# A change to a kernel

A Trainium2 kernel in raw Bass. Each change is traced through the code before it is run; then its result is given, and at the end why.

## The inputs

From the reference program:

~~~python
D_MODEL = 1024
BATCH = 1
SEQ = 256
DEPTH = 2
CHUNK = 64
GDN_HEADS = 8
GDN_DK = 128
GDN_DV = 128
GDN_CONV = 4
GDN_QK = GDN_HEADS * GDN_DK
GDN_V = GDN_HEADS * GDN_DV
GDN_IN = 2 * GDN_QK + 2 * GDN_V + 2 * GDN_HEADS
GDN_DT_MIN = 1e-3
GDN_DT_MAX = 1e-1
S5_GROUP = 16
S5_GROUPS = D_MODEL // S5_GROUP
S5_STATE = 64
S5_DT_MIN = 1e-3
S5_DT_MAX = 1e-1
D_FF = 11 * D_MODEL // 4
N_EXPERTS = 8
TOP_K = 2
D_FF_EXPERT = D_FF // 2
N_EVEN = (DEPTH + 1) // 2
N_ODD = DEPTH // 2
ALPHA = (2 * DEPTH) ** 0.25
BETA_INIT = (8 * DEPTH) ** -0.25
LN_EPS = 1e-5
NORM_EPS = 1e-6
DEPTH_2 = 1
PLE_DIM = 256
CONV_WIDTH = D_MODEL // 2
CONV_HEADS = 8
CONV_K = 3
SGU_WIDTH = D_MODEL // 2
SGU_HEADS = 8
SGU_HEAD_DIM = SGU_WIDTH // SGU_HEADS
CHUNK_2 = 128
MIX_WIDTH = CONV_WIDTH + SGU_WIDTH
IN_PROJ_WIDTH = 3 * CONV_WIDTH + 2 * SGU_WIDTH
N_GROUPS = 4
EXPERTS_PER_GROUP = 8
TOP_K_INNER = 2
D_EXPERT = D_MODEL // 2
EPS = 1e-6
_drawn_inputs = setup_inputs
def setup_inputs(seed=0):
    out = dict(first_inputs(seed))
    for name, value in second_inputs(seed + 1).items():
        if name != "x":
            out[name + "_2"] = value
    return out
def setup_inputs(seed=0):
    import zlib
    import numpy as np
    out = dict(_drawn_inputs(seed))
    spreads = {}
    factors = {'gdn_norm_g': 2.873,
     's5_lam_re': 8.0,
     's5_b_re': 3.083,
     's5_c_re': 3.142,
     'moe_b_router': 8.0,
     'g_sgu_2': 3.185,
     'b_group_2': 6.615,
     'b_router_2': 3.582,
     'g_ple_2': 7.891}
    for name, (base, spread) in spreads.items():
        noise = np.random.default_rng([zlib.crc32(name.encode()), seed]).standard_normal(out[name].shape)
        drawn = base * np.exp(spread * noise) if base else spread * noise
        out[name] = jnp.asarray(drawn.astype(out[name].dtype))
    for name, factor in factors.items():
        out[name] = (out[name] * factor).astype(out[name].dtype)
    return out
~~~

## The kernel

This version passes the check below. Parts that the changes do not touch are left out, as marked.

~~~python
from contextlib import ExitStack
from typing import NamedTuple
import numpy as np
import concourse.bass as bass
from concourse import mybir
F32 = mybir.dt.float32
F32R = mybir.dt.float32r
I32 = mybir.dt.int32
U32 = mybir.dt.uint32
ALU = mybir.AluOpType
ACT = mybir.ActivationFunctionType
AX = mybir.AxisListType
P = 128
SEQ, D = 256, 1024
HALVES, DC = SEQ // P, D // P
# ... lines 16 to 26 left out
EXPERTS, SLOTS1 = 8, 128
# ... lines 28 to 34 left out
UNIT = 4096
# ... lines 36 to 45 left out
        self.sem, self.n = sem, 0
# ... lines 47 to 50 left out
def program(nc, I, out, upto="all"):
    ctx = ExitStack()
    with ctx:
# ... lines 54 to 56 left out
        def sem(name):
            if name not in sems:
                sems[name] = ctx.enter_context(nc.semaphore(name))
            return sems[name]
# ... lines 61 to 65 left out
        (cum, negm, blk, first64, last64, before, ones, upto_t, blk32, half_mask, lvl4, lvl5,
# ... lines 67 to 71 left out
        psum = ctx.enter_context(nc.psum_tensor("psum", [P, 8, 512], F32))
        bank = [psum[:, i, :] for i in range(8)]
# ... lines 74 to 88 left out
        cs = Carver(small, 0, 56)
        stats = cs(HALVES, 2, 6)
        mv = cs(HALVES, 2)
        rstd = cs(HALVES, 1)
        rtmp = cs(HALVES, 1)
        g_cols = cs(3, DC)
        cs = Carver(front, 0, UNIT - 16 * P)
        w_ba = cs(DC, 16)
        conv_w = cs(QKV, TAPS)
        a_log, dt_bias = cs(HEADS), cs(HEADS)
        norm_g = cs(P)
        ba = cs(HALVES, 16)
        g_t, beta, sp_t, sp_a = (cs(HALVES, HEADS) for _ in range(4))
        rn = cs(HALVES, 2 * HEADS)
        gc, eg, kd_s, kb_s, kbg_s, rq_s = (cs(HALVES, HEADS) for _ in range(6))
        s_scale = cs(2 * HALVES, HEADS)
        oms, of = cs(HALVES, HEADS), cs(HALVES, HEADS)
        conv2_w = cs(CW // P, CONV2_TAPS)
        b_sp = cs(SGU_HEADS)
# ... lines 108 to 113 stand in the diff
        w_r2, b_r2 = cs(DC, GROUPS2 + EXPERTS2), cs(GROUPS2 + EXPERTS2)
        WORK, FFN_R_AT, K0_AT, SPLIT_AT, SPLIT = 30208, 20480, 26944, 9664, 4 * D + 4 * UNIT
        GX_AT = QKV * (2 * SEQ + TAPS - 1) + 2 * D
        GW_AT = GX_AT + D
        with nc.sbuf_tensor("sb_ring", [P, RING, UNIT], F32) as ring, \
                nc.sbuf_tensor("sb_xT", [P, DC, SEQ], F32) as xT, \
                nc.sbuf_tensor("sb_lnp", [P, 2, D], F32) as lnp, \
                nc.sbuf_tensor("sb_work", [P, WORK], F32) as work:
            pass
        ring_r = sb("ring_r", [P, RING, UNIT], F32R)
        xT_r = sb("xT_r", [P, DC, SEQ], F32R)
        lnp_r = sb("lnp_r", [P, 2, D], F32R)
        with nc.sbuf_tensor("sb_below_gw", [P, GW_AT], F32), \
                nc.sbuf_tensor("sb_gw_r", [P, 3, 2 * D], F32R) as gw_r:
            pass
# ... lines 129 to 138 left out
        hid_low = rounded("hid_low", FFN_R_AT + DC * SEQ, DC, SEQ)
        s5_x_low = hid_low
# ... lines 141 to 161 left out
        def bc(ap, axis, n):
            a = ap.unsqueeze(axis)
            shape = list(a.shape)
            shape[axis] = n
            return a.to_broadcast(shape)
# ... lines 167 to 170 left out
        x1_high = xT_r.rearrange("p k t -> p (k t)").rearrange("p (h d) -> p h d", h=HALVES)
# ... lines 172 to 183 left out
        def mm(o, lhsT, rhs, start=True, stop=True, **kw):
            return nc.tensor.matmul(o, lhsT, rhs, start=start, stop=stop, **kw)
        TSTAGE = {0: 0, 1: 1, 2: 2, 4: 3, 5: 4, 6: 5}
        D_S5IN, D_GLU, D_WIN2, D_WOUT2, D_PLE, D_END = 0, 8, 24, 44, 52, 60
        WOUT2_ORDER = ((0, 0), (0, 1), (1, 0), (1, 1), (0, 2), (0, 3), (1, 2), (1, 3))
        def dn_place(p):
            if p < D_GLU:
                return U_S5IN + p // 4, p % 4
            if p < D_WIN2:
                return U_GLU + (p - D_GLU) // 4, p % 4
# ... lines 194 to 199 left out
        def dn_columns(p):
            return p < D_GLU or D_WIN2 <= p < D_WIN2 + 12
        def dn_piece(tile, p):
            u, i = dn_place(p)
            if p < D_GLU:
# ... lines 205 to 207 left out
        def dn_buffer(p):
            t = s5_in_high if p < D_GLU else glu_high if p < D_WIN2 else mix_high if p < D_PLE else ple_high
            return t[:, p % 3, :].rearrange("p (k n) -> p k n", k=DC if dn_columns(p) else 2)
        def dn_high(act, p):
            if p < 3:
                act.wait_ge(sem(f"piece_loaded{p}"), 32)
            else:
                unit_ready(act, dn_place(p)[0])
            if p >= 3:
                act.wait_ge(sem("dense_used"), p - 2)
            act.activation(dn_buffer(p), dn_piece(ring, p), ACT.Copy).then_inc(sem("dense_high"), 1)
        def dn_low(v, p):
            v.wait_ge(sem("dense_high"), p + 1)
            v.tensor_tensor(dn_piece(ring_r, p), dn_piece(ring, p), dn_buffer(p).bitcast(F32), ALU.subtract)\
             .then_inc(sem("dense_low"), 1)
        def dn_columns_tensor(pe, p, o, xh, xlo):
            pe.wait_ge(sem("dense_low"), p + 1)
# ... lines 225 to 230 left out
        def dn_columns_high(pe, p, o, xh):
            pe.wait_ge(sem("dense_low"), p + 1)
# ... lines 233 to 239 left out
        def dn_rows_tensor(pe, p, o, xh, xlo):
            pe.wait_ge(sem("dense_low"), p + 1)
            i = dn_place(p)[1]
            wh_, wl_ = dn_buffer(p), dn_piece(ring_r, p)
            for h in range(HALVES):
                t = slice(h * P, (h + 1) * P)
                for k in range(2):
                    kk = 2 * i + k
                    mm(o[h], xh[:, kk, t], wh_[:, k, :], kk == 0, False)
                    mm(o[h], xlo[:, kk, t], wh_[:, k, :], False, False)
                    ins = mm(o[h], xh[:, kk, t], wl_[:, k, :], False, kk == DC - 1)
            ins.then_inc(sem("dense_used"), 1)
# ... lines 252 to 321 left out
        def turn_half_evacuate(eng, n, gain, dst, h):
            t = TSTAGE[n]
            for q in range(2):
# ... lines 325 to 329 left out
                else:
                    ins = eng.tensor_tensor(o, i, bc(gain[:, 4 * q:4 * q + 4], 2, P), ALU.mult)
# ... lines 332 to 343 left out
        S = cw(HEADS, P)
# ... lines 345 to 401 left out
        xT_flat = xT_r.rearrange("p k t -> p (k t)")
# ... lines 403 to 448 left out
        def gdn_tensor(pe):
# ... lines 450 to 488 left out
            for c, t in enumerate((first64, last64)):
                ins = mm(bank[3][:, 64 + 16 * c:80 + 16 * c], t, g_all)
            ins.then_inc(sem("gates_ps"), 1)
            for G in range(NGRP):
# ... lines 493 to 506 left out
                for i in range(HD):
                    for c, r in enumerate(CH):
                        kk = kT[:, h0 + i, h * P + CHUNK * c:h * P + CHUNK * (c + 1)]
                        mm(bank_own(4 + G % 2)[r, i, :], kk, kk)
                for i in range(HD):
                    for c, r in enumerate(CH):
# ... lines 513 to 563 left out
            for G in range(NGRP):
# ... lines 565 to 573 left out
                for i in range(HD):
                    j = HD * G + i
                    for c, r in enumerate(CH):
# ... lines 577 to 646 left out
        def gdn_scalar(act):
# ... lines 648 to 745 left out
            for h in range(HALVES):
                norm_root(act, 0, h)
                turn_half_evacuate(act, 0, None, xT_r, h)
        def gdn_vector(v):
# ... lines 750 to 772 left out
            dve_link(v, v.tensor_tensor(sp_t[:, :, :], ba[:, :, HEADS:], bc(dt_bias, 1, HALVES), ALU.add))
# ... lines 774 to 786 left out
            v.scalar_tensor_tensor(g_t[:, :, :], sp_t[:, :, :], -1.0, bc(a_log, 1, HALVES), ALU.mult, ALU.mult)\
             .then_inc(sem("gates_vector"), 1)
            v.wait_ge(sem("gates_vector"), 3)
            v.tensor_copy(gBo[:, :, :], bc(g_t.rearrange("p a b -> p (a b)"), 2, CHUNK)).then_inc(sem("gates_vector"), 1)
            v.wait_ge(sem("gates_act"), 4)
            dve_link(v, v.tensor_tensor(kb_s[:, :, :], rn[:, :, HEADS:], beta[:, :, :], ALU.mult))
            v.tensor_copy(kbBo[:, :, :], bc(kb_s.rearrange("p a b -> p (a b)"), 2, CHUNK)).then_inc(sem("gates_vector"), 1)
# ... lines 794 to 803 left out
            def masked(m, G):
# ... lines 805 to 808 left out
                v.tensor_tensor(grp(A_levels[m % 2], G), grp(LTo, G), bc(lvl[m], 1, HD), ALU.mult).then_inc(sem("a_done"), 1)
# ... lines 810 to 834 left out
            for m in range(6):
                for G in range(NGRP):
                    g = NGRP * m + G
                    idb = bc(ident_own, 1, HD)
# ... lines 839 to 874 left out
            for n in range(2 * HALVES):
# ... lines 876 to 884 left out
                for b in range(2):
# ... lines 886 to 888 left out
                    else:
                        v.wait_ge(sem("qs_ps"), 2 * (n - 1) + b + 1)
                        v.tensor_tensor(o_rows[rows, j, :], bank3(2 + b)[rows], bc(eg[rows, h, HD * b:HD * b + HD], 2, P),
# ... lines 892 to 928 left out
            def x_low(h):
                for q in range(2):
                    o = (slice(None), slice(4 * q, 4 * q + 4), slice(h * P, (h + 1) * P))
                    v.wait_ge(sem("xT_ready"), 2 * h + q + 1)
                    v.tensor_tensor(xl[o], bank3(2 * h + q), xT_r[o].bitcast(F32), ALU.subtract).then_inc(sem("xl_ready"), 1)
# ... lines 934 to 943 left out
        def gdn_gpsimd(g):
# ... lines 945 to 948 left out
            for h in range(HALVES):
                g.wait_ge(sem("z_done"), 4 + h + 1)
                z_h = zs[:, h, :].rearrange("p (e d) -> p e d", e=HEADS)
                g.tensor_tensor(z_h, z_h, bc(norm_g, 1, HEADS), ALU.mult).then_inc(sem("zg_done"), 1)
# ... lines 953 to 988 left out
        for b, nch in enumerate(FF_BLOCKS * 2):
# ... lines 990 to 1018 left out
        def ffn_tensor(pe):
            for s, (kind, b, c) in enumerate(FF_ORDER[:FF_LAST]):
# ... lines 1021 to 1034 left out
                else:
# ... lines 1036 to 1038 left out
                    for k in range(DC):
                        mm(o, wh_[:, k, :], xT_r[:, k, :], k == 0, False)
                        mm(o, wl_[:, k, :], xT_r[:, k, :], False, False)
# ... lines 1042 to 1058 left out
        def ffn_scalar(act):
            for s in range(FF_PIECES + 5):
# ... lines 1061 to 1082 left out
                for i, at_ in enumerate((26, 29, 33, 37)):
# ... lines 1084 to 1098 left out
            for p in range(3):
                dn_high(act, D_S5IN + p)
            norm_scalar(act, 1)
            turn_evacuate(act, 1, None, xT_r)
# ... lines 1103 to 1108 left out
        def ffn_vector(v):
# ... lines 1110 to 1125 left out
            for p in range(2):
                dn_low(v, D_S5IN + p)
# ... lines 1128 to 1134 left out
            for h in range(HALVES):
                for q in range(2):
                    o = (slice(None), slice(4 * q, 4 * q + 4), slice(h * P, (h + 1) * P))
                    v.wait_ge(sem("xT_ready"), 4 + 2 * h + q + 1)
                    v.tensor_tensor(s5_x_low[o], bank3(2 * h + q), xT_r[o].bitcast(F32), ALU.subtract)\
                     .then_inc(sem("xl_ready"), 1)
            dn_low(v, D_S5IN + 2)
# ... lines 1142 to 1145 left out
        def s5_prepare(v, s):
# ... lines 1147 to 1150 left out
            def st1(t):
                return bc(t[:, st], 2, 32)
# ... lines 1153 to 1220 left out
            for i, at_ in enumerate((25, 29, 33)):
# ... lines 1222 to 1258 left out
            def turn(m, lo, hi, part, first=0, n=PAIRS):
                i, a, o = slice(first, first + n), slice(lo, hi), slice(m + lo, m + hi)
                tmp = work[:, s5_tmp_at:s5_tmp_at + n * (hi - lo)].rearrange("p (a m) -> p a m", a=n)
                p_r, p_i = bc(pw_r[:, i], 2, hi - lo), bc(pw_i[:, i], 2, hi - lo)
                if part == 0:
                    half_product(v, cosT[:, i, o], cosT[:, i, a], p_r, sinT[:, i, a], p_i, tmp, ALU.subtract)
                else:
                    half_product(v, sinT[:, i, o], cosT[:, i, a], p_i, sinT[:, i, a], p_r, tmp, ALU.add)
            for at_, m in ((27, 2), (31, 4), (35, 8)):
                if s == at_:
                    square()
                    turn(m, 0, m, 0)
                if s == at_ + 1:
                    turn(m, 0, m, 1)
            if s == 37:
                square()
            if s in (38, 39):
                turn(16, 0, 16, s - 38)
            if s == 40:
                square()
# ... lines 1279 to 1284 stand in the diff
        k_own = [ft(D).rearrange("p (z c) -> p z c", z=DC)] + [lnp[:, i, :].rearrange("p (z c) -> p z c", z=DC) for i in range(2)]
        d_diag = spare[:, 3 * D:4 * D].rearrange("p (z c) -> p z c", z=DC)
        dec_rows = [early[:, i:i + PQ, :].rearrange("p a (b t) -> p (a b) t", t=NSTEP) for i in (0, 10)]
        GLU_AT = 26112
        glu_s = work[:, GLU_AT:GLU_AT + D].rearrange("p (h n) -> p h n", h=HALVES)
        glu_t = work[:, GLU_AT + D:GLU_AT + D + 512]
        sums_T = work[:, SPLIT_AT:SPLIT_AT + DC * SEQ].rearrange("p (k t) -> p k t", k=DC)
        centred = work[:, XN_AT:XN_AT + 2 * D].rearrange("p (h d) -> p h d", h=HALVES)
        def s5_in():
            return psum[:, 2:2 + PQ, 0:2 * NSTEP].rearrange("p i (r t) -> p i r t", r=2)
        y_all = work[:, y_at:y_at + STEP * 2 * D].rearrange("p (n r a c) -> p n r a c", n=STEP, r=2, a=PAIRS)
        own_all = psum[:, 6:8, 0:DC // 2 * (STEP - 1) * 32].rearrange("p b (q n c) -> p b q n c", q=DC // 2, n=STEP - 1)
        def own_step(pe):
            for q in range(DC):
                for part, b in enumerate((bbar_r, bbar_i)):
                    for i in range(PQ):
                        ins = mm(own_all[32 * i:32 * i + 32, q // 4, q % 4, :, :], b[:, PQ * q + i, :],
                                 y_all[:, 0:STEP - 1, part, PQ * q + i, :], part == 0, part == 1, skip_group_check=True)
            ins.then_inc(sem("k0_ps"), 1)
        def s5_tensor(pe):
            def projected(c):
                if c >= 2:
                    pe.wait_ge(sem("s5_u_done"), c - 1)
                dn_columns_tensor(pe, D_S5IN + c, bank[c % 2][:, 0:SEQ], xT_r, s5_x_low)
            def driven(q):
                pe.wait_ge(sem("s5_u_done"), q + 1)
                if q >= 1:
                    pe.wait_ge(sem("s5_pre"), q)
                for ri in range(2):
                    for s in range(STEP):
                        for i in range(PQ):
                            r = slice(32 * i, 32 * i + 32)
                            ins = mm(s5_in()[:, i, ri, :],
                                     bt[r, q, 2 * s + ri, :], uT[r, q, s::STEP], s == 0, s == STEP - 1)
                ins.then_inc(sem("s5_in_ps"), 1)
            def read_out(z):
                if z == 0:
                    pe.wait_ge(sem("k0_done"), PQ * (STEP - 1))
                    pe.wait_ge(sem("s5_pool"), 5)
                if z >= 2:
                    pe.wait_ge(sem("s5_gelu"), 2 * (z - 1))
                yb = bank[6 + z % 2][:, 0:SEQ].rearrange("p (n s) -> p n s", s=STEP)
                u = uT[:, z, :].rearrange("p (n s) -> p n s", s=STEP)
                mm(yb[:, :, STEP - 1], d_diag[:, z, :], u[:, :, STEP - 1], True, False, skip_group_check=True)
                for n in range(STEP - 1):
                    mm(yb[:, :, n:STEP - 1], k_own[n][:, z, :], u[:, :, 0:STEP - 1 - n], False, False, skip_group_check=True)
                pe.wait_ge(sem("s5_post"), z + 1)
                for part, y in enumerate((y_re, y_im)):
                    hh = rotb[z % 2][:, 4 + part, :, :]
                    for i in range(PQ):
                        mm(yb[32 * i:32 * i + 32, :, STEP - 1], y[0][:, PQ * z + i, :], hh[:, i, :], False, part == 1,
                           skip_group_check=True)
                    for n in range(STEP - 1):
                        for i in range(PQ):
                            ins = mm(yb[32 * i:32 * i + 32, 1:, n], y[n + 1][:, PQ * z + i, :], hh[:, i, 0:NSTEP - 1], False, part == 1,
                                     skip_group_check=True)
                ins.then_inc(sem("s5_y_ps"), 1)
            pe.wait_ge(sem("xl_ready"), 4 + 1)
            dn_columns_high(pe, D_S5IN, bank[0][:, 0:SEQ], xT_r)
            pe.wait_ge(sem("xl_ready"), 8)
            dn_columns_rest(pe, D_S5IN, bank[0][:, 0:SEQ], s5_x_low)
            for q in range(3):
                projected(2 * q + 1)
                driven(q)
                projected(2 * q + 2)
            projected(DC - 1)
# ... lines 1351 to 1362 stand in the diff
                    ins = pe.transpose(bank[2 * q + h][:, c * P:(c + 1) * P],
                                       xres[:, h, 512 * q + c * P:512 * q + (c + 1) * P], ident)
                ins.then_inc(sem("turned"), 1)
            def logits(h, q):
                pe.wait_ge(sem("xT_ready"), 4 * TSTAGE[2] + 2 * q + h + 1)
                for k in range(4 * q, 4 * q + 4):
                    ins = mm(bank[h][:, 0:EXPERTS], sums_T[:, k, h * P:(h + 1) * P], w_ln[:, 0, k, :], k == 0, k == DC - 1)
                if q == 1:
                    ins.then_inc(sem("logits_ps"), 1)
            def last_rows(h):
                t = slice(h * P, (h + 1) * P)
                for i in range(1, 4):
                    p = D_GLU + 12 + i
                    if h == 0:
                        pe.wait_ge(sem("dense_low"), p + 1)
                    wh_, wl_ = dn_buffer(p), dn_piece(ring_r, p)
                    for k in range(2):
                        kk = 2 * i + k
                        mm(bank[6 + h][:, :], xT_r[:, kk, t], wh_[:, k, :], False, False)
# ... lines 1382 to 1393 stand in the diff
            last_rows(1)
            turned(0, 1)
            logits(0, 0)
            logits(1, 0)
            logits(0, 1)
            turned(1, 1)
            logits(1, 1)
            awake(6, 4)
        def s5_scalar(act):
            act.wait_ge(sem("xl_ready"), 8)
            def decay_row(z):
                if z >= 2:
                    act.wait_ge(sem("s5_scan"), z - 1)
                for r in range(2):
                    act.activation(dec_rows[z % 2][:, PQ * r:PQ * (r + 1), 1:], bc(decay4[:, PQ * z:PQ * (z + 1)], 2, NSTEP - 1),
                                   ACT.Copy).then_inc(sem("dec_ready"), 1)
            def own_blocks(n):
                for i in range(PQ):
                    r = slice(32 * i, 32 * i + 32)
                    act.activation(k_own[n][r, :, r].rearrange("p (b q) c -> p b q c", b=2), own_all[r, :, :, n, :], ACT.Copy)\
                       .then_inc(sem("k0_done"), 1)
            for c in range(DC):
                if c in (1, 2):
                    decay_row(c - 1)
                if c == 3:
                    act.wait_ge(sem("k0_ps"), 1)
                    act.wait_ge(sem("s5_pool"), 4)
                if c >= 3 and c - 3 < STEP - 1:
                    own_blocks(c - 3)
                if c + 3 < DC:
                    dn_high(act, D_S5IN + c + 3)
# ... lines 1425 to 1437 stand in the diff
            load_norm(act, 2)
            for p in range(D_GLU + 3, D_GLU + 8):
                dn_high(act, p)
            def gate(j, h):
                act.wait_ge(sem("dense_used"), D_GLU + (8, 14 + 2 * h)[j])
                if j > 0:
                    act.wait_ge(sem("glu_done"), h + 1)
                act.activation(glu_s[:, h, :], bank[4 * j + 2 + h][:, :], ACT.Sigmoid).then_inc(sem("glu_sig"), 1)
            def evacuated(h, q):
                act.wait_ge(sem("turned"), 4 * TSTAGE[2] + 2 * q + h + 1)
                act.activation(sums_T[:, 4 * q:4 * q + 4, h * P:(h + 1) * P], bank3(2 * q + h), ACT.Copy).then_inc(sem("xT_ready"), 1)
            for p in range(D_GLU + 8, D_GLU + 11):
                dn_high(act, p)
            gate(0, 0)
            gate(0, 1)
            for p in range(D_GLU + 11, D_WIN2):
                dn_high(act, p)
# ... lines 1455 to 1458 left out
            gate(1, 1)
            evacuated(0, 1)
            norm_root(act, 2, 0)
            evacuated(1, 1)
            norm_root(act, 2, 1)
            split_high(act, 0, 1)
        def s5_gpsimd(g):
            for t in dec_rows:
                g.memset(t[:, :, 0:1], 0.0).then_inc(sem("s5_pool"), 1)
            g.wait_ge(sem("k0_ps"), 1)
            g.memset(k_own[0], 0.0).then_inc(sem("s5_pool"), 1)
            g.wait_ge(sem("rows_normed"), rows_at(1) + 4)
            g.memset(lnp[:, :, :], 0.0).then_inc(sem("s5_pool"), 1)
            for z in range(DC):
                g.tensor_scalar(d_diag[:, z, :], ident, s5_d[:, z:z + 1], None, ALU.mult).then_inc(sem("d_made"), 1)
# ... lines 1474 to 1479 stand in the diff
            def turned_in(q):
                B = rotb[q % 2]
                drive = s5_in().rearrange("p i r t -> p r i t")
                v.wait_ge(sem("s5_in_ps"), q + 1)
                if q >= 2:
                    v.wait_ge(sem("s5_out"), q - 1)
                v.tensor_tensor(B[:, 0:2], drive, turning(cosT, q), ALU.mult)
                v.tensor_tensor(B[:, 2:4], drive, turning(sinT, q), ALU.mult).then_inc(sem("s5_pre"), 1)
            def summed(z):
                B = rotb[z % 2]
                v.wait_ge(sem("s5_pre"), z + 1)
                v.tensor_tensor(B[:, 0], B[:, 0], B[:, 3], ALU.add)
                v.tensor_tensor(B[:, 1], B[:, 1], B[:, 2], ALU.subtract).then_inc(sem("s5_turned"), 1)
            def scanned(z):
                B = rotb[z % 2]
                v.wait_ge(sem("s5_turned"), z + 1)
                v.wait_ge(sem("s5_pool"), 2)
                v.wait_ge(sem("dec_ready"), 2 * (z + 1))
                v.tensor_tensor_scan(B[:, 2:4].rearrange("p r i t -> p (r i t)"), dec_rows[z % 2].rearrange("p a t -> p (a t)"),
                                     B[:, 0:2].rearrange("p r i t -> p (r i t)"), 0.0, ALU.mult, ALU.add).then_inc(sem("s5_scan"), 1)
            def turned_out(z):
                B = rotb[z % 2]
                v.wait_ge(sem("s5_scan"), z + 1)
                if z >= 2:
                    v.wait_ge(sem("s5_y_ps"), z - 1)
                v.tensor_tensor(B[:, 4:6], B[:, 2:4], turning(cosT, z), ALU.mult)
                v.tensor_tensor(B[:, 6:8], B[:, 2:4], turning(sinT, z), ALU.mult).then_inc(sem("s5_out"), 1)
            def out_summed(z):
                B = rotb[z % 2]
                v.wait_ge(sem("s5_out"), z + 1)
# ... lines 1510 to 1519 stand in the diff
                for c in (2 * q + 4, 2 * q + 5):
                    if c < DC:
                        dn_low(v, D_S5IN + c)
                if q >= 2:
                    out_summed(q - 2)
                if 1 <= q <= DC:
                    summed(q - 1)
                if q >= 4:
                    hid_split(v, q - 4)
# ... lines 1529 to 1541 stand in the diff
                v.tensor_tensor(glu_t, glu_s[:, h, :], bank[4 * j + h][:, :], ALU.mult).then_inc(sem("glu_done"), 1)
                v.wait_ge(sem("glu_done"), 2 * j + h + 1)
                xs = xres[:, h, 512 * j:512 * j + 512]
                v.scalar_tensor_tensor(xs, xs, ALPHA, glu_t, ALU.mult, ALU.add).then_inc(sem("glu_summed"), 1)
            def moments(j, h):
                v.wait_ge(sem("glu_summed"), 2 * j + h + 1)
                ins = v.bn_stats(stats[:, h, j, :], xres[:, h, 512 * j:512 * j + 512])
                if j == 1:
                    row_moments(v, 2, h, ins)
            for h in range(HALVES):
                summed(0, h)
                moments(0, h)
                for p in ((D_GLU + 11, D_GLU + 12), (D_GLU + 13, D_GLU + 14, D_GLU + 15))[h]:
                    dn_low(v, p)
            split_low(v, 0, 0)
# ... lines 1557 to 1574 left out
        def hid_split(v, z):
            v.wait_ge(sem("s5_gelu"), 2 * z + 2)
            v.tensor_tensor(hid_low[:, z, :], s5_hid[:, z, :], xT_r[:, z, :].bitcast(F32), ALU.subtract)\
             .then_inc(sem("hid_split"), 1)
# ... lines 1579 to 1601 left out
        mask1, comb1 = ew(HALVES, EXPERTS), ew(HALVES, EXPERTS)
        rank1 = ew(EXPERTS + 1, HALVES)
        gate1 = ew(EXPERTS + 1, HALVES)
# ... lines 1605 to 1608 left out
        def rank_tensor(pe, n, mask, ne):
            pe.wait_ge(sem("mask_ready"), 2 * n + 1)
            mm(bank[0][:, 0:ne], before, mask[:, 0, :])
            mm(bank[0][:, ne:2 * ne], ones, mask[:, 0, :], True, False)
            mm(bank[0][:, ne:2 * ne], before, mask[:, 1, :], False, True)
            mm(bank[1][:, 0:ne], ones, mask[:, 0, :], True, False)
            mm(bank[1][:, 0:ne], ones, mask[:, 1, :], False, True).then_inc(sem("rank_ps"), 1)
# ... lines 1616 to 1654 left out
        LAST_EXPERT = EXPERTS - 1
        def m1_pe_names(e):
# ... lines 1657 to 1659 left out
            if e == EXPERTS:
# ... lines 1661 to 1665 left out
        def m1_act_names(e):
# ... lines 1667 to 1669 left out
            if e == EXPERTS:
# ... lines 1671 to 1673 left out
        def m1_dve_names(e):
# ... lines 1675 to 1677 left out
            if e == EXPERTS:
# ... lines 1679 to 1682 left out
        def m1_counts(names_of):
            table, n = {}, 0
            for e in range(-1, EXPERTS + 1):
# ... lines 1686 to 1715 left out
        def moe1_tensor(pe):
            rank_tensor(pe, 0, mask1, EXPERTS)
# ... lines 1718 to 1726 left out
            def combine(last=False):
                for i in (0, 2, 1, 3) if last else range(4):
                    if last:
                        pe.wait_ge(dved, M1_DVE[EXPERTS, f"ol{i % 2}"])
# ... lines 1731 to 1793 left out
            for e in range(EXPERTS):
# ... lines 1795 to 1849 left out
        def moe1_scalar(act):
# ... lines 1851 to 1858 left out
            def outputs(e):
                if e < EXPERTS:
                    act.wait_ge(ped, M1_PE[e - 1, "d2b"])
                for i in range(2):
                    if e == EXPERTS:
# ... lines 1864 to 1887 left out
            for e in range(EXPERTS):
# ... lines 1889 to 1918 left out
            outputs(EXPERTS)
# ... lines 1920 to 1929 left out
        def moe1_vector(v):
# ... lines 1931 to 1937 left out
            for h in range(HALVES):
                v.wait_ge(sem("logits_ps"), h + 1)
                ins = v.scalar_tensor_tensor(lg[:, h, 0:EXPERTS], sums_ln[:, 0, :], mv[:, h, 0:1], bank[h][:, 0:EXPERTS], ALU.mult, ALU.add)
            dve_link(v, ins)
            for h in range(HALVES):
                v.wait_ge(sem("rstd_ready"), 2 * 2 + h + 1)
                ins = v.scalar_tensor_tensor(lgE[:, h, :], lg[:, h, 0:EXPERTS], rstd[:, h, :], sums_ln[:, 1, :], ALU.mult, ALU.add)
# ... lines 1945 to 1953 left out
            rank_vector(v, 0, EXPERTS, mask1)
            dve_link(v, v.tensor_scalar(rank1[:, 0:EXPERTS, :].rearrange("p e h -> p h e"), mask1[:, :, :], 1.0, None, ALU.subtract))
# ... lines 1956 to 1972 left out
            def combined(e, *parts):
                for i in parts:
# ... lines 1975 to 1992 left out
            def weighted():
# ... lines 1994 to 1997 left out
                v.tensor_copy(gate1[:, 0:EXPERTS, :].rearrange("p e h -> p h e"), comb1[:, :, :]).then_inc(sem("mask_ready"), 1)
                flags_vector(v, EXPERTS, ((0, SLOTS1),))
# ... lines 2000 to 2007 left out
            for e in range(EXPERTS):
# ... lines 2009 to 2041 left out
            outputs(EXPERTS)
            combined(EXPERTS, 0, 2, 1, 3)
            v.wait_ge(step, M1_DVE[EXPERTS, "c3"])
# ... lines 2045 to 2273 left out
        def moe2_vector(v):
# ... lines 2275 to 2287 left out
            dve_link(v, v.tensor_tensor(ohG[:, :, :], bc(iota[:, 0:GROUPS2], 1, HALVES),
# ... lines 2289 to 2355 left out
        OVER_EXPERTS = (EXPERTS, EXPERTS2, EXPERTS2)
# ... lines 2357 to 2367 left out
        def overflow_sync(sp, n):
            with sp.If(over_flag(sp, n) == 1):
                loaded = sem(f"over_loaded{n}")
                if n == 0:
                    with sp.Fori(0, EXPERTS) as it:
# ... lines 2373 to 2396 left out
        def overflow_body_tensor(pe, n):
            nb, x = len(OVER_BLOCKS[n]), OVER_X[n]
            step = sem(f"over_step{n}")
            with pe.Fori(0, OVER_EXPERTS[n]) as it:
# ... lines 2401 to 2409 left out
                for b, nch in enumerate(OVER_BLOCKS[n]):
# ... lines 2411 to 2436 left out
        def overflow_scalar(act, n):
            nb = len(OVER_BLOCKS[n])
            step = sem(f"over_step{n}")
            with act.If(over_flag(act, n) == 1):
                with act.Fori(0, OVER_EXPERTS[n]) as it:
# ... lines 2442 to 2449 left out
                    for b, nch in enumerate(OVER_BLOCKS[n]):
# ... lines 2451 to 2459 left out
        def overflow_vector(v, n, flag=None):
# ... lines 2461 to 2463 left out
            with v.If((over_flag(v, n) if flag is None else flag) == 1):
                v.tensor_scalar(iota_over, iota, float(OVER_FIRST[n] + 1), None, ALU.add).then_inc(step, 1)
                with v.Fori(0, OVER_EXPERTS[n]) as it:
# ... lines 2467 to 2473 left out
                    for b, nch in enumerate(OVER_BLOCKS[n]):
# ... lines 2475 to 2510 left out
        def x2_round(act, n):
            t = TSTAGE[n]
            for h in range(HALVES):
                for q in range(2):
                    o = (slice(None), slice(4 * q, 4 * q + 4), slice(h * P, (h + 1) * P))
                    act.wait_ge(sem("xT_ready"), 4 * t + 2 * h + q + 1)
                    act.activation(xT_r[o], x2_whole[o], ACT.Copy).then_inc(sem("x_rounded"), 1)
        def x2_split(v, n, *halves):
            m = 0 if n == 4 else 1
            for h in halves or range(HALVES):
                for q in range(2):
                    o = (slice(None), slice(4 * q, 4 * q + 4), slice(h * P, (h + 1) * P))
                    v.wait_ge(sem("x_rounded"), 10 * m + 2 * h + q + 1)
                    v.tensor_tensor(x2_low[o], x2_whole[o], xT_r[o].bitcast(F32), ALU.subtract).then_inc(sem("x_split"), 1)
        def mix2_tensor(pe):
            pe.wait_ge(sem("x_split"), 4)
            dn_columns_rest(pe, D_WIN2, bank[0][:, 0:SEQ], x2_low)
            for j in range(3):
                for c in range(1 if j == 0 else 0, NC2):
                    dn_columns_tensor(pe, D_WIN2 + NC2 * j + c, bank[2 * j + c // 2][:, SEQ * (c % 2):SEQ * (c % 2) + SEQ],
                                      xT_r, x2_low)
                if j == 0:
                    pe.wait_ge(sem("mix2_operand"), HALVES)
                    for h in range(HALVES):
                        ins = mm(bank[6][:, h * P:(h + 1) * P], ones, r_diag[:, h, :])
                    ins.then_inc(sem("side_ps"), 1)
            for j in range(2):
# ... lines 2538 to 2542 left out
                for i in range(4):
                    dn_rows_tensor(pe, D_WIN2 + 12 + 4 * j + i, o, xT_r, x2_low)
# ... lines 2545 to 2560 left out
            for p, (j, i) in enumerate(WOUT2_ORDER):
# ... lines 2562 to 2568 left out
                if p < 6:
                    dn_rows_tensor(pe, D_WOUT2 + p, (bank[4 + 2 * j][:, :], bank[5 + 2 * j][:, :]), y2_high, y2_low)
            def last_rows(h):
                t = slice(h * P, (h + 1) * P)
                for p in (6, 7):
                    if h == 0:
                        pe.wait_ge(sem("dense_low"), D_WOUT2 + p + 1)
# ... lines 2576 to 2610 left out
        def mix2_scalar(act):
            mix2_loads(act)
            for c in range(NC2):
                dn_high(act, D_WIN2 + 3 + c)
# ... lines 2615 to 2618 left out
            for p in range(D_WIN2 + 7, D_WIN2 + 17):
                dn_high(act, p)
# ... lines 2621 to 2623 left out
            dn_high(act, D_WIN2 + 17)
            dn_high(act, D_WIN2 + 18)
            for j in range(2):
# ... lines 2627 to 2630 left out
                if j == 0:
                    for p in (D_WIN2 + 19, D_WOUT2, D_WOUT2 + 1):
                        dn_high(act, p)
# ... lines 2634 to 2636 left out
            for p in range(D_WOUT2 + 2, D_WOUT2 + 6):
                dn_high(act, p)
# ... lines 2639 to 2641 left out
            for p in range(D_WOUT2 + 6, D_PLE):
                dn_high(act, p)
            norm_scalar(act, 5)
        def mix2_vector(v):
            for h in range(HALVES):
                row_sums(v, 4, xres, h)
            dn_low(v, D_WIN2 + 3)
# ... lines 2649 to 2653 left out
            v.tensor_tensor(wsT[:, :, :], wsT[:, :, :], bc(upto_t, 1, SGU_HEADS), ALU.mult).then_inc(sem("mix2_operand"), 1)
            for p in range(D_WIN2 + 4, D_WIN2 + 8):
                dn_low(v, p)
# ... lines 2657 to 2660 left out
            for c in range(NC2):
                dn_low(v, D_WIN2 + 8 + c)
# ... lines 2663 to 2669 left out
            for c in range(NC2):
                dn_low(v, D_WIN2 + 12 + c)
# ... lines 2672 to 2679 left out
            dn_low(v, D_WIN2 + 16)
# ... lines 2681 to 2683 left out
            for p in (D_WIN2 + 17, D_WIN2 + 18, D_WIN2 + 19, D_WOUT2, D_WOUT2 + 1):
                dn_low(v, p)
# ... lines 2686 to 2695 left out
            dn_low(v, D_WOUT2 + 2)
            for h in range(HALVES):
                v.wait_ge(sem("mixed_ps"), h + 1)
                o = vg[:, h, :].rearrange("p (e d) -> p e d", e=SGU_HEADS)
                dve_link(v, v.tensor_tensor(o, bank[2 + h][:, :].rearrange("p (e d) -> p e d", e=SGU_HEADS), bc(b_sp, 2, SD), ALU.add))
                v.tensor_tensor(vg[:, h, :], vg[:, h, :], ug[:, h, :], ALU.mult).then_inc(sem("ysgu_done"), 1)
            for p in range(D_WOUT2 + 3, D_WOUT2 + 6):
                dn_low(v, p)
# ... lines 2704 to 2707 left out
            for p in range(D_WOUT2 + 6, D_PLE):
                dn_low(v, p)
# ... lines 2710 to 2716 left out
            def evacuated(h, q):
                v.wait_ge(sem("turned"), 4 * TSTAGE[5] + 2 * q + h + 1)
                v.tensor_tensor(xT[:, 4 * q:4 * q + 4, h * P:(h + 1) * P], bank3(4 + 2 * q + h),
                                bc(g_cols[:, 1, 4 * q:4 * q + 4], 2, P), ALU.mult).then_inc(sem("xT_ready"), 1)
# ... lines 2721 to 2754 left out
        def sums_evacuate(v):
            for m, i in enumerate(QUARTERS):
                v.wait_ge(sem("turned"), 4 * TSTAGE[6] + m + 1)
                v.tensor_tensor(quarter(ple_whole, i), combine_bank(i).rearrange("p (c t) -> p c t", c=4),
                                bc(g_cols[:, 2, 4 * (i % 2):4 * (i % 2) + 4], 2, P), ALU.mult).then_inc(sem("xT_ready"), 1)
        def sums_round(act):
            for m, i in enumerate(QUARTERS):
                act.wait_ge(sem("xT_ready"), 4 * TSTAGE[6] + m + 1)
                act.activation(quarter(xT_r, i), quarter(ple_whole, i), ACT.Copy).then_inc(sem("x_rounded"), 1)
        def sums_split(v):
            for m, i in enumerate(QUARTERS):
                v.wait_ge(sem("x_rounded"), 10 + m + 1)
                v.tensor_tensor(quarter(ple_low, i), quarter(ple_whole, i), quarter(xT_r, i).bitcast(F32), ALU.subtract)\
                 .then_inc(sem("x_split"), 1)
        def ple_tensor(pe):
            pe.wait_ge(sem("x_split"), 14)
            for p in range(5):
                j = p // 4
                dn_rows_tensor(pe, D_PLE + p, (bank[4 + 2 * j][:, :], bank[5 + 2 * j][:, :]), xT_r, ple_low)
            for h in range(HALVES):
                t = slice(h * P, (h + 1) * P)
                for i in range(1, 4):
                    p = D_PLE + 4 + i
                    if h == 0:
                        pe.wait_ge(sem("dense_low"), p + 1)
                    wh_, wl_ = dn_buffer(p), dn_piece(ring_r, p)
                    for k in range(2):
                        kk = 2 * i + k
                        mm(bank[6 + h][:, :], xT_r[:, kk, t], wh_[:, k, :], False, False)
                        mm(bank[6 + h][:, :], ple_low[:, kk, t], wh_[:, k, :], False, False)
                        ins = mm(bank[6 + h][:, :], xT_r[:, kk, t], wl_[:, k, :], False, kk == DC - 1)
                ins.then_inc(sem("dense_used"), 1)
        PLE_MULS = (1, 3, 5, 6)
        def ple_scalar(act):
            late_loads(act)
            dn_high(act, D_PLE + 3)
# ... lines 2791 to 2798 left out
            for p in range(D_PLE + 4, D_END - 1):
                dn_high(act, p)
            gate(0)
            gate(1)
            dn_high(act, D_END - 1)
# ... lines 2804 to 2816 left out
        def ple_vector(v):
            v.wait_ge(sem("dense_low"), D_PLE + 2)
            dn_low(v, D_PLE + 2)
            for h in range(HALVES):
                row_sums(v, 6, xres, h)
            for p in range(D_PLE + 3, D_END - 1):
                dn_low(v, p)
            v.wait_ge(sem("side_kept"), 2 + 4)
            for i in range(4):
                j, h = i // 2, i % 2
                if i == 1:
                    dn_low(v, D_END - 1)
# ... lines 2829 to 2844 left out
        LAST = {"gdn": 1, "ffn": 2, "s5": 3, "moe1": 4, "mix2": 5, "moe2": 6, "all": 7}[upto]
        STORES = 2 * HALVES if LAST == 7 else HALVES
        block = ctx.enter_context(nc.Block())
        @block.sync
        def _(sp):
# ... lines 2850 to 2854 left out
            def released(u):
# ... lines 2856 to 2868 left out
                elif u < U_MOE1:
                    sp.wait_ge(sem("dense_used"), D_GLU + 4 * (u - U_GLU + 1))
# ... lines 2871 to 2890 left out
            for name, dst in (("w_r1", w_r1), ("b_r1", b_r1), ("w_r2", w_r2), ("b_r2", b_r2), ("ln_cols", ln_cols)):
                sp.dma_start(dst, I[name]).then_inc(sem("router_loaded"), 16)
# ... lines 2893 to 2897 left out
            if LAST >= 2:
# ... lines 2899 to 2910 left out
            if LAST >= 3:
# ... lines 2912 to 2922 left out
            if LAST >= 4:
# ... lines 2924 to 2932 left out
                for e in range(EXPERTS):
# ... lines 2934 to 2943 left out
            if LAST >= 5:
# ... lines 2945 to 2949 left out
            if LAST >= 6:
# ... lines 2951 to 2969 left out
            if LAST >= 7:
# ... lines 2971 to 2974 left out
            nst = {1: 0, 2: 1, 3: 2, 4: 4, 5: 5, 6: 6, 7: 7}[LAST]
            src = xn if LAST == 7 else xres
            if LAST == 7:
                for h in range(HALVES):
                    sp.wait_ge(sem("ple_sig"), 5 + h)
                    sp.dma_start(out[h, :, 0:512], xn[:, h, 0:512]).then_inc(sem("stored"), 16)
                for h in range(HALVES):
                    sp.wait_ge(sem("rows_normed"), rows_at(7) + h + 1)
                    sp.dma_start(out[h, :, 512:], xn[:, h, 512:]).then_inc(sem("stored"), 16)
            for h in range(HALVES if LAST < 7 else 0):
                sp.wait_ge(sem("rows_normed"), rows_at(nst) + 2 * h + 2)
                sp.dma_start(out[h], src[:, h, :]).then_inc(sem("stored"), 16)
            sp.wait_ge(sem("stored"), 16 * STORES)
        @block.tensor
        def _(pe):
            gdn_tensor(pe)
            turn_tensor(pe, 0, xres)
            phase_end(pe, 1)
            awake(8, 4)
# ... lines 2994 to 2999 stand in the diff
                turn_half(pe, 1, xres, 1)
                pe.wait_ge(sem("xT_ready"), 4 * (TSTAGE[1] + 1))
            if LAST >= 3:
                s5_tensor(pe)
            if LAST >= 4:
                moe1_tensor(pe)
                overflow_tensor(pe, 0)
                awake(24, 0)
                turn_half(pe, 4, xres, 0)
                turn_half(pe, 4, xres, 1)
                pe.wait_ge(sem("xT_ready"), 4 * (TSTAGE[4] + 1) - 2)
                awake(6, 0)
                pe.wait_ge(sem("x_rounded"), 4)
                dn_columns_high(pe, D_WIN2, bank[0][:, 0:SEQ], xT_r)
                phase_end(pe, 4)
            if LAST >= 5:
                mix2_tensor(pe)
            if LAST >= 6:
                moe2_tensor(pe)
                sums_tensor(pe)
            if LAST >= 7:
                ple_tensor(pe)
        @block.scalar
        def _(act):
            gdn_scalar(act)
            phase_end(act, 1)
            if LAST >= 2:
                ffn_scalar(act)
            if LAST >= 3:
                s5_scalar(act)
            if LAST >= 4:
                moe1_scalar(act)
                overflow_scalar(act, 0)
                for p in range(D_WIN2, D_WIN2 + 3):
                    dn_high(act, p)
# ... lines 3035 to 3037 left out
            if LAST >= 5:
                mix2_scalar(act)
            if LAST >= 6:
                moe2_scalar(act)
                overflow_scalar(act, 1)
                for p in range(D_PLE, D_PLE + 2):
                    dn_high(act, p)
                sums_round(act)
                dn_high(act, D_PLE + 2)
            if LAST >= 7:
                ple_scalar(act)
        @block.vector
        def _(v):
            gdn_vector(v)
            phase_end(v, 1)
            if LAST >= 2:
                ffn_vector(v)
            if LAST >= 3:
                s5_vector(v)
            if LAST >= 4:
# ... lines 3058 to 3060 left out
                    row_sums(v, 3, xres, h)
                for h in range(HALVES):
                    norm_half(v, 3, xres, xres, h)
                turn_evacuate(v, 4, g_cols[:, 0, :], x2_whole)
                x2_split(v, 4)
                phase_end(v, 4)
            if LAST >= 5:
                mix2_vector(v)
            if LAST >= 6:
                overflow_vector(v, 1, moe2_vector(v))
                sums_evacuate(v)
                sums_split(v)
            if LAST >= 7:
                ple_vector(v)
        @block.gpsimd
# ... lines 3076 to 3081 stand in the diff
                for p in range(D_WIN2, D_WIN2 + 3):
                    dn_low(g, p)
                phase_end(g, 4)
            if LAST >= 6:
                for p in range(D_PLE, D_PLE + 2):
                    dn_low(g, p)
            if LAST >= 7:
                ple_gpsimd(g)
def kernel(**inputs):
    import concourse.bacc as _bacc
    from concourse.bass_utils import run_bass_kernel_spmd as _run
    arrays = layouts(inputs)
    nc = _bacc.Bacc("TRN2", target_bir_lowering=False, num_devices=1, dynamic_dma_scratch_size=512)
    I = {name: nc.dram_tensor(name, a.shape, F32, kind="ExternalInput").ap() for name, a in arrays.items()}
    out = nc.dram_tensor("out", (HALVES, P, D), F32, kind="ExternalOutput").ap()
# ... lines 3097 to 3117 left out
def layouts(inp):
# ... lines 3119 to 3137 left out
    A["ln_cols"] = np.stack([chunkcols(inp[n][1, 0]) for n in ("ln_g", "ln_b")], axis=1)
# ... lines 3139 to 3160 left out
    A["w_r1"], A["b_r1"] = kchunks(inp["moe_w_router"][0]), rep(inp["moe_b_router"][0])
# ... lines 3162 to 3192 left out
    exps = [blocks(inp["moe_w1"][0, e], inp["moe_w3"][0, e], inp["moe_w2"][0, e]) for e in range(EXPERTS)]
# ... lines 3194 to 3201 left out
~~~

## The check

Each version is built for the chip and then run in the instruction-level simulator with its race detector on. The run must end, and the outputs must be finite and agree with the reference within bounds. A version can fail by a data race, a semaphore race, a deadlock, NaN or inf, wrong values, a read of memory that it has not written, or a refusal by the build. The simulator fills memory that was never written with NaN and refuses most reads of bytes that still belong to an earlier tile.

## Change 1, to the kernel above

~~~diff
--- before.py
+++ after.py
@@ -108,6 +108,7 @@
         s5_d = cs(DC)
         ln_cols = cs(2, DC)
         w_ln = cs(2, DC, EXPERTS)
+        w_ln_sum = cs(2, 4, EXPERTS)
         sums_ln = cs(2, EXPERTS)
         idx_u = sb("idx_u", [P, HALVES, 8], U32)
         w_r1, b_r1 = cs(DC, EXPERTS), cs(EXPERTS)
@@ -1279,6 +1280,22 @@
             for i in range(4):
                 if s == 41 + i:
                     turn(32, 16 * (i // 2), 16 * (i // 2) + 16, i % 2)
+        def router_sums_gpsimd(g):
+            g.wait_ge(sem("router_loaded"), 80)
+            for m in range(2):
+                g.tensor_tensor(w_ln[:, m, :, :], w_r1, bc(ln_cols[:, m, :], 2, EXPERTS), ALU.mult).then_inc(sem("ln_scaled"), 1)
+            for i, n in enumerate((4, 2, 1)):
+                g.wait_ge(sem("ln_scaled"), 2 + i)
+                parts = (w_ln, w_ln_sum)[i > 0]
+                g.tensor_tensor(w_ln_sum[:, :, 0:n, :], parts[:, :, 0:n, :], parts[:, :, n:2 * n, :], ALU.add).then_inc(sem("ln_scaled"), 1)
+        def router_sums_tensor(pe):
+            pe.wait_ge(sem("ln_scaled"), 5)
+            mm(bank[4][:, 512 - 2 * EXPERTS:512].rearrange("p (m e) -> p m e", m=2), ones, w_ln_sum[:, :, 0, :]).then_inc(sem("k0_ps"), 1)
+        def router_sums_vector(v):
+            ps = bank[4][:, 512 - 2 * EXPERTS:512].rearrange("p (m e) -> p m e", m=2)
+            v.wait_ge(sem("k0_ps"), 2)
+            v.tensor_scalar(sums_ln[:, 0, :], ps[:, 0, :], -1.0, None, ALU.mult)
+            v.tensor_tensor(sums_ln[:, 1, :], ps[:, 1, :], b_r1, ALU.add).then_inc(sem("ln_scaled"), 1)
         ft = Carver(work, s5_tmp_at, WORK)
         PQ = PAIRS // DC
         rotb = [ft(8, PQ, NSTEP) for _ in range(2)]
@@ -1351,12 +1368,15 @@
             for q in range(3, DC):
                 driven(q)
                 read_out(q - 3)
-            pe.wait_ge(sem("ln_scaled"), 1)
-            for m in range(2):
-                for k in range(DC):
-                    mm(bank[0][:, EXPERTS * m:EXPERTS * (m + 1)], ones, w_ln[:, m, k, :], k == 0, k == DC - 1)
-            for z in range(DC - 3, DC):
-                read_out(z)
+            def glu_rows(j, i):
+                pe.wait_ge(sem("hid_split"), 2 * i + 2)
+                dn_rows_tensor(pe, D_GLU + 4 * j + i, (bank[2 * j][:, :], bank[2 * j + 1][:, :]), xT_r, hid_low)
+            read_out(DC - 3)
+            read_out(DC - 2)
+            pe.wait_ge(sem("ln_scaled"), 6)
+            glu_rows(0, 0)
+            glu_rows(0, 1)
+            read_out(DC - 1)
             def turned(h, q):
                 pe.wait_ge(sem("glu_summed"), 2 * q + h + 1)
                 for c in range(4):
@@ -1382,12 +1402,9 @@
                         mm(bank[6 + h][:, :], hid_low[:, kk, t], wh_[:, k, :], False, False)
                         ins = mm(bank[6 + h][:, :], xT_r[:, kk, t], wl_[:, k, :], False, kk == DC - 1)
                 ins.then_inc(sem("dense_used"), 1 + h)
-            pe.wait_ge(sem("s5_gelu"), 2 * DC)
-            pe.wait_ge(sem("ln_scaled"), 2)
             for j in range(4):
-                for i in range(4 if j < 3 else 1):
-                    pe.wait_ge(sem("hid_split"), 2 * i + 2)
-                    dn_rows_tensor(pe, D_GLU + 4 * j + i, (bank[2 * j][:, :], bank[2 * j + 1][:, :]), xT_r, hid_low)
+                for i in range(2 if j == 0 else 0, 4 if j < 3 else 1):
+                    glu_rows(j, i)
             last_rows(0)
             turned(0, 0)
             turned(1, 0)
@@ -1425,13 +1442,15 @@
                 act.wait_ge(sem("dense_used"), D_S5IN + c + 1)
                 act.activation(uT[:, c, :], bank[c % 2][:, 0:SEQ], ACT.Copy).then_inc(sem("s5_u_done"), 1)
             for q in range(DC):
-                if q == DC - 1:
-                    act.wait_ge(sem("s5_in_ps"), DC)
-                    for i in range(3):
-                        dn_high(act, D_GLU + i)
-                act.wait_ge(sem("s5_y_ps"), q + 1)
                 if q + 2 < DC:
                     decay_row(q + 2)
+                if q == DC - 3:
+                    act.wait_ge(sem("s5_in_ps"), DC)
+                    for i in range(2):
+                        dn_high(act, D_GLU + i)
+                if q == DC - 1:
+                    dn_high(act, D_GLU + 2)
+                act.wait_ge(sem("s5_y_ps"), q + 1)
                 y = bank[6 + q % 2][:, 0:SEQ]
                 act.activation(xT_r[:, q, :], y, ACT.Gelu).then_inc(sem("s5_gelu"), 1)
                 act.activation(s5_hid[:, q, :], y, ACT.Gelu).then_inc(sem("s5_gelu"), 1)
@@ -1474,6 +1493,8 @@
             g.wait_ge(sem("d_made"), DC)
             g.wait_ge(sem("k0_done"), PQ)
             g.tensor_tensor(k_own[0], k_own[0], d_diag, ALU.add).then_inc(sem("s5_pool"), 1)
+            dn_low(g, D_GLU)
+            dn_low(g, D_GLU + 1)
         def s5_vector(v):
             def turning(t, q):
                 return bc(t[:, PQ * q:PQ * (q + 1), :], 1, 2)
@@ -1510,10 +1531,7 @@
                 v.tensor_tensor(B[:, 4], B[:, 4], B[:, 7], ALU.subtract)
                 v.tensor_tensor(B[:, 5], B[:, 5], B[:, 6], ALU.add).then_inc(sem("s5_post"), 1)
             dn_low(v, D_S5IN + 3)
-            v.wait_ge(sem("router_loaded"), 80)
-            for m in range(2):
-                ins = v.tensor_tensor(w_ln[:, m, :, :], w_r1, bc(ln_cols[:, m, :], 2, EXPERTS), ALU.mult)
-            ins.then_inc(sem("ln_scaled"), 1)
+            router_sums_vector(v)
             for q in range(DC + 2):
                 if q < DC:
                     turned_in(q)
@@ -1529,13 +1547,11 @@
                 if 1 <= q <= DC:
                     scanned(q - 1)
                     turned_out(q - 1)
+            v.wait_ge(sem("dense_low"), D_GLU + 2)
+            dn_low(v, D_GLU + 2)
             hid_split(v, DC - 2)
-            dn_low(v, D_GLU)
-            v.tensor_scalar(sums_ln[:, 0, :], bank[0][:, 0:EXPERTS], -1.0, None, ALU.mult)
-            v.tensor_tensor(sums_ln[:, 1, :], bank[0][:, EXPERTS:2 * EXPERTS], b_r1, ALU.add).then_inc(sem("ln_scaled"), 1)
-            dn_low(v, D_GLU + 1)
             hid_split(v, DC - 1)
-            for p in range(D_GLU + 2, D_GLU + 11):
+            for p in range(D_GLU + 3, D_GLU + 11):
                 dn_low(v, p)
             def summed(j, h):
                 v.wait_ge(sem("glu_sig"), 2 * j + h + 1)
@@ -2994,6 +3010,7 @@
             if LAST >= 2:
                 ffn_tensor(pe)
                 own_step(pe)
+                router_sums_tensor(pe)
                 awake(16, 4)
                 turn_half(pe, 1, xres, 0)
                 awake(6, 4)
@@ -3076,6 +3093,8 @@
         def _(g):
             gdn_gpsimd(g)
             phase_end(g, 1)
+            if LAST >= 2:
+                router_sums_gpsimd(g)
             if LAST >= 3:
                 s5_gpsimd(g)
             if LAST >= 4:
~~~

### Trace

1. Hunks in order.
- `w_ln_sum = cs(2, 4, EXPERTS)`: 64 more floats in the `front` carver.
- `router_sums_gpsimd/tensor/vector`: router sums move to GpSimd, one matmul into `bank[4][:, 496:512]`, two VectorE reads of it; semaphores `ln_scaled`, `k0_ps`.
- `s5_tensor`: the bank 0 sums go; `glu_rows(0,0)` and `(0,1)` (banks 0, 1) run before `read_out(7)`; the `s5_gelu` 16 wait goes.
- `s5_scalar`: `decay_row(q + 2)` precedes the `s5_y_ps` wait; pieces 8 and 9 are rounded at q = 5, piece 10 at q = 7.
- `s5_gpsimd`: `dn_low` for pieces 8 and 9.
- `s5_vector`: calls `router_sums_vector`; waits `dense_low` 10; does pieces 10 onward.
- Block bodies call the new functions.

2. Space. `front` has 4096 - 2048 = 2048 floats. The printed carvings come to roughly 1240 with `w_r2` at 288 + 36, so 64 more fit.

3. GpSimd tree. `router_loaded` 80 is five DMAs of 16, the full count. Two products raise `ln_scaled` to 2. Trip i = 0 waits 2 and writes four chunks from `w_ln[0:4] + w_ln[4:8]`; i = 1 waits 3 and folds 4 to 2; i = 2 waits 4 and folds 2 to 1, reaching 5. The in-place output has the same index as its first input, and the second input is disjoint. TensorE waits 5, VectorE brings 6. All operands are in SBUF. Values equal the sum over eight chunks, and `ones` finishes it over partitions.

4. `k0_ps`: `own_step` raises it to 1, the router matmul to 2. Could a waiter for 1 be met by the wrong one? Matmuls complete in program order on TensorE, so 1 is always `own_step`. VectorE waits 2.

5. In the S5 phase `dense_low` now has two writers. Could GpSimd's increment stand in for piece 7's? Piece 8's `dn_low(g, D_GLU)` needs `dense_high` 9. ScalarE first passes `act.wait_ge(sem("s5_in_ps"), DC)`, which needs `driven(7)`, hence `s5_u_done` 8, hence piece 7 projected after `dense_low` 8. So GpSimd's counts are 9 and 10, and VectorE's `v.wait_ge(sem("dense_low"), D_GLU + 2)` holds piece 11's count behind them. An instruction on GpSimd completes when all eight cores have, so 9 precedes 10.

6. Deadlock? ScalarE at q = 5 waits `s5_in_ps` 8. TensorE issues `driven(7)` before `read_out(4)`, and q = 4 has already waited `s5_y_ps` 5, so it is met. `decay_row(7)` at q = 5 waits `s5_scan` 6; scan 5 belongs to VectorE's trip 6, whose `hid_split(2)` needs `s5_gelu` 6, already given. `decay_row(z)` also protects its buffer: `s5_scan` z - 1 covers scan z - 2.
TensorE's `glu_rows(0,1)` needs `hid_split` 4 (VectorE trip 7, `s5_gelu` 8) and `dense_low` 10 (GpSimd, past `s5_pool` 5, which `read_out(0)` needed already). VectorE's `turned_out(7)` needs `s5_y_ps` 6, from `read_out(5)`, before the GLU rows. `out_summed(7)` comes in trip 9, ahead of the `dense_low` wait. `read_out(7)` can proceed.

7. GLU banks. Banks 0 and 1 last held projections 6 and 7, whose ScalarE evacuation gave `s5_u_done` 8, awaited by `driven(7)`. For j = 1 (banks 2, 3) and j = 3 (banks 6, 7), does the removed `s5_gelu` 16 wait leave a gap? `glu_rows(0,3)` waits `hid_split` 8, and `hid_split(7)` waits `s5_gelu` 16. That closes it. `glu_high`'s placement is left out, so its earlier writes cannot be judged against other residents of those bytes.

8. Bank 4. The matmul writes columns 496 to 511. `awake(16, 4)` and `awake(6, 4)` follow; `awake` is left out, and its second argument may be a bank. VectorE reads only after its `xT_ready` waits for both halves. The second half's transposes follow both `awake` calls on TensorE, so those are complete by then. Whether `awake` covers columns 496 onward is not printed.

9. What next writes bank 4? `s5_in()` is `psum[:, 2:2 + PQ, 0:2 * NSTEP]`. `own_all` with three `k_own` blocks gives STEP 4, so NSTEP 64 and 128 columns; PQ is 4 from the 32-row blocks. So `driven(q)` writes banks 2 to 5, and i = 2 writes bank 4, columns 0 to 127. Bytes do not overlap the sums. The Trainium skill's PSUM page, however, states that TensorE writing and VectorE reading one bank and quadrant at once is an error even at disjoint columns, with wrong data read, and asks for semaphores by bank.

10. Is the read ordered before `driven(0)`? On TensorE the chain is `xl_ready` 8, piece 0, `projected(1)` with `dense_low` 2, then `driven(0)` with `pe.wait_ge(sem("s5_u_done"), q + 1)`, that is 1; `s5_pre` applies only for q >= 1. On ScalarE, trip c = 0 does `dn_high` of piece 3 after `dense_used` 1, then copies `uT` and gives `s5_u_done` 1. None of these waits on VectorE past `xl_ready` 8 and `dense_low` 2.
On VectorE, after `xl_ready` 8 come `dn_low` of piece 2, some left-out lines, `dn_low(v, D_S5IN + 3)` (needs `dense_high` 4), then the two bank 4 reads. The first thing TensorE awaits that follows these reads is `dense_low` or `s5_pre` from later work: `driven(1)` waits `s5_pre` 1, and `ln_scaled` 6 comes only before the GLU rows. `projected(2)` is issued after `driven(0)`. So nothing orders the reads against `driven(0)`.

11. Can they meet in time? From `dense_used` 1, ScalarE rounds 1024 elements in about 1 µs, VectorE subtracts 1024 fp32 in over 1 µs and then reads. TensorE meanwhile runs the projection of piece 1 at 256 columns per matmul, a couple of microseconds, then `driven(0)`. The two arrive at bank 4 at about the same time, all 128 partitions of it being touched.

12. Neighbours. `logits` reads `w_ln` after TensorE's `ln_scaled` 6. `sums_ln` is read later on VectorE only.

13. Weighing. Waits, counts and values close. The fault met first is the unordered bank 4 pair: the reads in `router_sums_vector` against `driven(0)`. Doubt remains over whether the detector flags disjoint columns of one bank when the accesses do not overlap in time. The forecast is a data race by PSUM bank conflict.

Verdict before the run: it fails with a data race (chance of passing: 36 in 100).

### Result

The version failed with a data race.

~~~text
PsumBankConflict: PSUM bank conflict (core 0): PE WRITE(psum) and the earlier DVE READ(psum) both use PSUM bank 4, partitions 0-31, and nothing orders them: the earlier instruction is DVE instruction #655 and engine PE is only synchronized with DVE instructions through #651.
Prior Instruction I-13759 : DVE TensorTensor out=[dt.float32@sb_front_set+900:[[4096, 128], [1, 8]]] in=[dt.float32@psum_set+2552:[[4096, 128], [1, 8]], dt.float32@sb_front_set+972:[[4096, 128], [1, 8]]] op=AluOpType.add  update:S[ln_scaled]++1
Current Instruction I-4266 :  PE Matmult out=[dt.float32@psum_set+2048:[[4096, 128], [1, 64]]] in=[dt.float32@sb_work_set+1953792:[[30208, 32], [4, 64]], dt.float32@sb_work_set+1933312:[[30208, 32], [1, 128]]] start_tensor_calc=True stop_tensor_calc=False tile_size=(32, 128) tile_position=(64, 0) 
~~~

## Trying a fix

Steps 9 and 10 found this fault. DVE instruction #655, the `b_r1` add of `router_sums_vector`, reads bank 4; the PE matmul at `psum_set+2048`, `tile_position=(64, 0)`, is `driven(0)` with i = 2. PE is synchronized only through #651, so `driven(0)` must first wait for `ln_scaled` 6.

~~~diff
--- before.py
+++ after.py
@@ -1326,4 +1326,6 @@
             def driven(q):
                 pe.wait_ge(sem("s5_u_done"), q + 1)
+                if q == 0:
+                    pe.wait_ge(sem("ln_scaled"), 6)
                 if q >= 1:
                     pe.wait_ge(sem("s5_pre"), q)
@@ -1374,5 +1376,4 @@
             read_out(DC - 3)
             read_out(DC - 2)
-            pe.wait_ge(sem("ln_scaled"), 6)
             glu_rows(0, 0)
             glu_rows(0, 1)
~~~

The sixth `ln_scaled` increment sits on the second bank 4 read, so both reads end before `driven(0)` writes. VectorE needs only `k0_ps` 2 and `dense_high` 4 there, and the latter needs `dense_used` 1, all issued before `driven(0)`, so no cycle closes. Later PE work stays covered by the earlier wait. The remaining risk is a hidden second fault, chiefly the earlier rounding into `glu_high`, whose placement is left out. Chance of passing: 82 in 100.

The patched version passed the check.

The run confirms that the moved wait closes the order; the version was not run on a chip. The patch cures the fault and keeps every part of the change. The wait holds `driven(0)` behind the VectorE reads and behind the VectorE work queued ahead of them, such as `dn_low(v, D_S5IN + 3)`. The forecast's "VectorE needs only `k0_ps` 2 and `dense_high` 4" guessed at left-out VectorE lines; the run bears out only that nothing deadlocks. The printed code shows no second place to mend.

## Why change 1 failed

The rule goes by bank and 32-partition quadrant, not by bytes, as the check applies it and the Trainium skill's PSUM page states it. In the kernel before the change the sums lay in bank 0, which `driven` never writes, and `ln_scaled` 2 preceded the next writes there. On a chip, accesses that met would raise an error and could return wrong read data. Whether they would meet was not run.

The trace in hindsight. Step 10 decided it, with step 9 supplying the banks: it followed the waits in front of `driven(0)` and found none behind the reads. Step 5's "holds piece 11's count behind them" is loosely labelled: the first count held is piece 10's, from `dn_low(v, D_GLU + 2)`, which raises `dense_low` to 11. Its conclusion stands. The message confirms 64 columns per matmul, and offsets 900 and 972 agree with step 2's total. Step 11's timing was a guess over left-out projection lines and was not needed: the checker objects to missing order, which settles step 13's doubt about disjoint columns. Step 8's doubt about `awake` rests on left-out lines; the patched version keeps the sums in bank 4 and passed, so the check found no fault there.

To carry over. When a small result is parked in unused columns of a PSUM bank, list every later access to that bank by another engine in the same 32-partition quadrants, whatever its columns, and check that each engine's first one that is not ordered before the reads is ordered after the last read, by a direct wait or through a chain of waits.
